# A change to a kernel

A Trainium2 kernel in Tile. Each change is traced through the code before it is run; then its result is given, and at the end why.

## The inputs

From the reference program:

~~~python
D_MODEL = 1024
BATCH = 1
SEQ = 1024
DEPTH = 1
PLE_DIM = 256
D_FF = 2816
SSM_GROUP_CH = 16
SSM_GROUPS = 32
D_SSM = SSM_GROUPS * SSM_GROUP_CH
SSM_STATE = 64
GMLP_HEADS = 8
GMLP_HEAD_DIM = 64
D_GMLP = GMLP_HEADS * GMLP_HEAD_DIM
CHUNK = 128
D_IN = D_SSM + 2 * D_GMLP + 2 * D_MODEL
LN_EPS = 1e-5
DEEPNORM_ALPHA = (2.0 * DEPTH) ** 0.25
DEEPNORM_BETA = (8.0 * DEPTH) ** -0.25
kernel_name = "hybrid_s5_gmlp_macaron_deepnorm"
_first_inputs = setup_inputs
_narrow_inputs = setup_inputs
~~~

The reference program's inputs, by name, type and shape:

~~~text
x: float32 [1, 1024, 1024]
p: float32 [1, 1, 1024, 256]
ffn1_w_in: float32 [1, 1024, 5632]
ffn1_w_out: float32 [1, 2816, 1024]
ln1_g: float32 [1, 1024]
ln1_b: float32 [1, 1024]
mix_w_in: float32 [1, 1024, 3584]
ssm_lambda_re: float32 [1, 32, 64]
ssm_lambda_im: float32 [1, 32, 64]
ssm_log_dt: float32 [1, 32]
ssm_b_re: float32 [1, 32, 64, 16]
ssm_b_im: float32 [1, 32, 64, 16]
ssm_c_re: float32 [1, 32, 16, 64]
ssm_c_im: float32 [1, 32, 16, 64]
ssm_d: float32 [1, 512]
ssm_glu_w: float32 [1, 512, 512]
ssm_glu_b: float32 [1, 512]
gmlp_ln_g: float32 [1, 512]
gmlp_ln_b: float32 [1, 512]
gmlp_w_s: float32 [1, 8, 128, 128]
gmlp_b_s: float32 [1, 8, 128]
up_a: float32 [1, 512, 1024]
up_b: float32 [1, 512, 1024]
mix_w_out: float32 [1, 1024, 1024]
ln2_g: float32 [1, 1024]
ln2_b: float32 [1, 1024]
ffn2_w_in: float32 [1, 1024, 5632]
ffn2_w_out: float32 [1, 2816, 1024]
ln3_g: float32 [1, 1024]
ln3_b: float32 [1, 1024]
ple_w_proj: float32 [1, 256, 1024]
ple_w_gate: float32 [1, 1024, 1024]
~~~

## The kernel

This version passes the check below. Parts that the changes do not touch are left out, as marked.

~~~python
import math
from contextlib import ExitStack
import concourse.bass as bass
import concourse.tile as tile
from concourse import mybir
from concourse.masks import make_identity
from concourse._compat import with_exitstack
F32 = mybir.dt.float32
F32R = mybir.dt.float32r
I32 = mybir.dt.int32
AF = mybir.ActivationFunctionType
ALU = mybir.AluOpType
PSUM = bass.MemoryType.PSUM
DRAM = bass.MemoryType.DRAM
P = 128
T = 1024
D = 1024
NT = T // P
KD = D // P
FF = 2816
NF = FF // P
HT = T // 2
HK = KD // 2
# ... lines 24 to 27 left out
NCK = T // QS
DS = NG * CH
HEADS = 8
HD = 64
CHUNK = 128
EPS = 1e-5
ALPHA = 2.0 ** 0.25
WBUFS = 5
# ... lines 36 to 45 stand in the diff
    nc = tc.nc
    DVE, ACT, POOL, PE = nc.vector, nc.scalar, nc.gpsimd, nc.tensor
    def pool(name, bufs=1, side="left", **kw):
        return tc.tile_pool(name=name, bufs=bufs, side=side, **kw)
    const = ctx.enter_context(pool("const"))
    wraw_p = ctx.enter_context(pool("wraw", RAWBUFS))
    wsp_p = ctx.enter_context(pool("wsp", WBUFS))
    ps = ctx.enter_context(tc.tile_pool(name="ps", bufs=6, space=PSUM))
    pst = ctx.enter_context(tc.tile_pool(name="pst", bufs=2, space=PSUM))
    dram = ctx.enter_context(tc.tile_pool(name="dram", bufs=1, space=DRAM))
    def bank(name):
        return ps.tile([P, 512], F32, name=name, tag="mm")
    def tbank(name):
        return pst.tile([P, 512], F32, name=name, tag="tr")
    def split(hi, lo, src):
        ACT.copy(out=hi, in_=src)
        DVE.tensor_sub(out=lo, in0=src, in1=hi.bitcast(F32))
    pe_us = [0.0]
    put_off = []
    def defer(us, key, fn):
        put_off.append((pe_us[0] + us, key, fn))
# ... lines 67 to 74 left out
    def tick():
        run_due(lambda e: e[0] <= pe_us[0])
    def need_all():
        run_due(lambda e: True)
    def need(*keys):
        run_due(lambda e: e[1] in keys)
    jobs, job_at = [], {}
    made = {}
    def add_job(key, kind, raws):
        job_at[key] = len(jobs)
        jobs.append((key, kind, raws))
    def add_unit(key, pieces):
        add_job(key, "unit", [pieces])
    def cols(w, c0, n):
        return w[:, c0:c0 + n].rearrange("(k p) c -> p k c", p=P)
    w1i, w1o = t["ffn1_w_in"][0], t["ffn1_w_out"][0]
    w2i, w2o = t["ffn2_w_in"][0], t["ffn2_w_out"][0]
# ... lines 92 to 104 stand in the diff
        for si in range(len(sweeps)):
            if si:
                order = order[-WBUFS:] + order[:-WBUFS]
# ... lines 108 to 114 stand in the diff
    for m in range(KD):
        for nm, c0 in (("ga", 3 * DS), ("gb", 3 * DS + D)):
            add_unit((nm, m), [(0, 1024, cols(wm, c0 + m * P, P))])
    for q in range(2):
        add_unit(("gl", q), [(0, 1024, t["ssm_glu_w"][0][q * 256:(q + 1) * 256, :].rearrange("(k p) c -> p k c", p=P))])
# ... lines 120 to 126 stand in the diff
                                      .rearrange("(k p) c -> p k c", p=P))])
        add_unit(("pp", dh), [(0, 1024, wpp[:, dh * 512:(dh + 1) * 512].rearrange("(k p) c -> p k c", p=P))])
    loads = [(ji, pieces) for ji, (_, _, raws) in enumerate(jobs) for pieces in raws]
    first_load, n_loads = [], 0
    for _, _, raws in jobs:
        first_load.append(n_loads)
        n_loads += len(raws)
    loaded, g_loaded = [], {}
    phase = {}
    def load_raws(upto):
        while len(loaded) <= min(upto, len(loads) - 1):
            i = len(loaded)
            ji, pieces = loads[i]
            raw = wraw_p.tile([P, 1024], F32, name=f"wr{i}", tag="raw")
# ... lines 141 to 145 left out
            loaded.append(raw)
    def load_g(ji):
        key, kind, _ = jobs[ji]
        if kind == "out" and ji not in g_loaded and key[0] in phase:
            nm, _, si, f = key
            tts = phase[nm]["sweeps"][si]
            g = phase[nm]["graw"].tile([P, 3 * P], F32, name=f"gr_{nm}_{si}_{f}", tag="graw")
            i = 0
            while i < len(tts):
# ... lines 155 to 157 left out
                nc.sync.dma_start(out=g[:, i * P:(i + n) * P], in_=phase[nm]["g_d"][f][:, tts[i] * P:(tts[i] + n) * P])
# ... lines 159 to 161 left out
    def make_jobs(upto, loading=True):
        while n_made[0] <= min(upto, len(jobs) - 1):
            i = n_made[0]
            key, kind, raws = jobs[i]
            if kind in ("pair", "pre") and kind not in phase or kind == "out" and key[0] not in phase:
                return
            li = first_load[i]
            load_raws(li + len(raws) - 1)
            if kind in ("pair", "pre"):
                bs = pair_tiles(i, phase["pre" if kind == "pre" else "pair"][1])
                if raws:
                    for _ in pair_steps(i, loaded[li], loaded[li + 1], bs):
                        pass
                for b, d in zip(bs, pre_d[key[-1]] if kind == "pre" or not raws else ()):
                    for x in range(2):
                        if kind == "pre":
                            nc.gpsimd.dma_start(out=d[x], in_=b[x].bitcast(F32))
# ... lines 179 to 184 stand in the diff
                w, (o_nm, f) = None, (key[0], key[-1])
                if raws or kind == "out" and order_of(key).index(f) >= WBUFS:
                    w = (wsp_p.tile([P, 1024], F32R, name=f"wh{i}", tag="hi"),
                         wsp_p.tile([P, 1024], F32R, name=f"wl{i}", tag="lo"))
                    on_chip[o_nm, f] = w
                made[key] = on_chip[o_nm, f]
                if raws:
                    split(*w, loaded[li])
# ... lines 193 to 195 left out
                elif w:
                    for x in range(2):
                        nc.sync.dma_start(out=w[x].bitcast(F32), in_=mo_d[f][x])
                if kind == "out":
                    load_g(i)
                    g, ph = g_loaded.pop(i), phase[key[0]]
                    gh = ph["ghl"].tile([P, 3 * P], F32R, name=f"gh{i}", tag="gh")
                    gl = ph["ghl"].tile([P, 3 * P], F32R, name=f"gl{i}", tag="gl")
                    n = len(ph["sweeps"][key[2]]) * P
                    split(gh[:, :n], gl[:, :n], g[:, :n])
                    made[key] += (gh, gl)
            n_made[0] += 1
            upto_l = li + len(raws) - 1 + RAWBUFS
            while loading and len(loaded) <= min(upto_l, len(loads) - 1):
                load_raws(len(loaded))
    order_of = lambda key: out_order[key[0], key[2]]
    pre_d = [[[dram.tile([P, n], F32, name=f"pre{f}_{b}_{x}") for x in range(2)] for b, n in enumerate((1024, 1024, 1024, 512))]
             for f in range(len(PRE_AT))]
    mo_d = [[dram.tile([P, 1024], F32, name=f"mo{f}_{x}") for x in range(2)] for f in range(KD)]
    def pair_tiles(i, sm):
        return [(wsp_p.tile([P, 1024], F32R, name=f"wh{b}{i}", tag="hi"),
                 wsp_p.tile([P, 1024], F32R, name=f"wl{b}{i}", tag="lo")) for b in "ast"] + \
            [(sm.tile([P, 512], F32R, name=f"wh4_{i}", tag="h4"), sm.tile([P, 512], F32R, name=f"wl4_{i}", tag="l4"))]
    def pair_views(bs):
        v = lambda a, o: a[:, o:o + 512].rearrange("p (k c) -> p k c", c=P)
        return {nm: (v(bs[b][0], o), v(bs[b][1], o)) for nm, b, o in
                (("A11", 0, 0), ("A12", 0, 512), ("S1", 1, 0), ("S2", 1, 512), ("S3", 2, 0), ("S4", 2, 512), ("A22", 3, 0))}
    def pair_steps(i, rg, ru, bs):
        sp_ = phase["pair"][0]
        s12 = sp_.tile([P, 1024], F32, name=f"s12_{i}", tag="s")
        s34 = sp_.tile([P, 1024], F32, name=f"s34_{i}", tag="s")
        a11, a12, a21, a22 = rg[:, :512], rg[:, 512:], ru[:, :512], ru[:, 512:]
        s1, s2, s3, s4 = s12[:, :512], s12[:, 512:], s34[:, :512], s34[:, 512:]
        split(*bs[0], rg)
# ... lines 230 to 239 stand in the diff
    def take(key, ahead):
        make_jobs(job_at[key] + ahead)
        return made.pop(key)
    def unit(key, inner):
        hi, lo = take(key, AHEAD)
        v = lambda a: a.rearrange("p (k c) -> p k c", c=inner)
        return v(hi), v(lo)
    ident = const.tile([P, P], F32, name="ident")
    make_identity(nc, ident)
    VEC, n_rows = {}, 2 * CH
    for nm, v in (("lre", t["ssm_lambda_re"][0].rearrange("(t a) p -> t (a p)", a=2)),
                  ("lim", t["ssm_lambda_im"][0].rearrange("(t a) p -> t (a p)", a=2)),
                  *((f"{gb}{i}", t[f"ln{i}_{gb}"][0].rearrange("(k p) -> k p", p=P)) for i in (1, 2, 3) for gb in "gb"),
                  ("bs", t["gmlp_b_s"][0]), ("glu", t["ssm_glu_b"][0].rearrange("(j p) -> j p", p=P))):
        VEC[nm] = (n_rows, v)
        n_rows += v.shape[0]
    vecs = const.tile([P, P], F32, name="vecs")
# ... lines 257 to 264 stand in the diff
        ldt = rows[0:CH, P:P + 2]
        nc.gpsimd.dma_start(out=ldt, in_=t["ssm_log_dt"][0].rearrange("(t a) -> t a", a=2))
        POOL.tensor_copy(out=rows[0:CH, 0:P].rearrange("t (a p) -> t a p", a=2),
                         in_=ldt.unsqueeze(2).to_broadcast([CH, 2, NS]))
        return rows
    def turn_vecs(rows):
        tb = tbank("vecs_t")
        PE.transpose(tb[:, 0:P], rows[:, 0:P], ident)
        ACT.copy(out=vecs, in_=tb[:, 0:P])
    def load_ln(p, g, b, n, nm):
        gt = p.tile([P, n], F32, name=f"lng_{nm}", tag="lng")
        bt = p.tile([P, n], F32, name=f"lnb_{nm}", tag="lnb")
        for i, (w, v) in enumerate(((gt, g), (bt, b))):
            nc.gpsimd.dma_start(out=w, in_=v[0].partition_broadcast(P))
        return gt, bt
    small = ctx.enter_context(pool("small", 3))
    def normalize(y, n, nm):
        nst = n // 512
        st = small.tile([P, 2, 6], F32, name=f"st_{nm}", tag="st")
        for i in range(nst):
            DVE.bn_stats(out=st[:, i, :], in_=y[:, i * 512:(i + 1) * 512])
        mv = small.tile([P, 2], F32, name=f"mv_{nm}", tag="mv")
        DVE.bn_aggr(out=mv, in_=st[:, :nst, :].rearrange("p a b -> p (a b)"))
        r = small.tile([P, 4], F32, name=f"rs_{nm}", tag="rs")
        h, rv, w = r[:, 0:1], r[:, 1:2], r[:, 2:3]
        DVE.tensor_scalar(out=h, in0=mv[:, 1:2], scalar1=EPS, scalar2=0.5, op0=ALU.add, op1=ALU.mult)
        DVE.tensor_scalar(out=rv.bitcast(I32), in0=h.bitcast(I32), scalar1=-0.5,
                          scalar2=float(0x5F3759DF - (1 << 22) - (1 << 31)), op0=ALU.mult, op1=ALU.add)
        for _ in range(3):
            DVE.scalar_tensor_tensor(out=w, in0=rv, scalar=h, in1=rv, op0=ALU.mult, op1=ALU.mult)
            DVE.scalar_tensor_tensor(out=rv, in0=w, scalar=-1.5, in1=rv, op0=ALU.add, op1=ALU.mult)
        DVE.tensor_scalar(out=y, in0=y, scalar1=mv[:, 0:1], scalar2=rv, op0=ALU.subtract, op1=ALU.mult)
    def to_T(src, xh, xl, tt, nm, tmp=None, gbT=None, qs=(0, 1)):
        for q in qs:
            tb = tbank(f"xt_{nm}_{tt}_{q}")
            for i in range(4):
                k = 4 * q + i
                PE.transpose(tb[:, i * P:(i + 1) * P], src[:, k * P:(k + 1) * P], ident)
            if gbT is not None:
                xf = tmp.tile([P, 512], F32, name=f"xf_{nm}_{tt}_{q}", tag="sg")
                for i in range(4):
                    k = 4 * q + i
                    ACT.activation(out=xf[:, i * P:(i + 1) * P], in_=tb[:, i * P:(i + 1) * P], func=AF.Identity,
                                   scale=vec(f"g{gbT}")[:, k:k + 1], bias=vec(f"b{gbT}")[:, k:k + 1])
                tb = xf
            split(xh[:, 4 * q:4 * q + 4, tt * P:(tt + 1) * P], xl[:, 4 * q:4 * q + 4, tt * P:(tt + 1) * P],
                  tb.rearrange("p (k c) -> p k c", c=P))
    halves = {}
    def to_blocks(src, xc, tt, nm, tmp, gbT=None, qs=(0, 1)):
        j, h = tt % 4, tt // 4
        for q in qs:
            tb = tbank(f"xt_{nm}_{tt}_{q}")
            for i in range(4):
                k = 4 * q + i
                PE.transpose(tb[:, i * P:(i + 1) * P], src[:, k * P:(k + 1) * P], ident)
            if q == 0:
                halves[nm, tt] = tmp.tile([P, 1024], F32, name=f"xr_{nm}_{tt}", tag="s")
            xr = halves[nm, tt][:, q * 512:(q + 1) * 512]
            if gbT is None:
# ... lines 324 to 329 left out
            def put(name, x):
                cs = slice(j * P, (j + 1) * P)
                split(xc[name][0][:, :, cs], xc[name][1][:, :, cs], x.rearrange("p (k c) -> p k c", c=P))
            if (h, q) != (1, 0):
                put(("B11", "B21", None, "B22")[2 * h + q], xr)
        if 1 not in qs or h == 0:
            return
        x11, x12, x21, x22 = (halves[nm, j + 4 * h_][:, q_ * 512:(q_ + 1) * 512] for q_ in range(2) for h_ in range(2))
        sub = lambda o, a, b: DVE.tensor_tensor(out=o, in0=a, in1=b, op=ALU.subtract)
        sub(x11, x12, x11)
        put("T1", x11)
        sub(x12, x22, x12)
        sub(x22, x22, x11)
        put("T2", x22)
# ... lines 344 to 361 stand in the diff
            PE.matmul(idle[:, 0:P], lhsT=ident, rhs=ident, start=True, stop=True)
    def mm3(acc, a, b, start, stop):
        (ah, al), (bh, bl) = a, b
        PE.matmul(acc, lhsT=ah, rhs=bh, start=start, stop=False)
        PE.matmul(acc, lhsT=ah, rhs=bl, start=False, stop=False)
        PE.matmul(acc, lhsT=al, rhs=bh, start=False, stop=stop)
        pe_us[0] += 3 * 0.216 * bh.shape[-1] / 512
    def three(acc, terms):
        n = len(terms)
        for i, (a, b) in enumerate(terms):
            tick()
            mm3(acc, a, b, i == 0, i == n - 1)
    def at(w, *ix):
        return w[0][ix], w[1][ix]
    def snake(accs, n, lhs, rhs, done):
        order = list(range(0, n, 2))
        if snaked[0]:
            order.reverse()
        snaked[0] = not snaked[0]
        for q in order:
            for i, acc in enumerate(accs):
                tick()
                for k in (q, q + 1):
                    mm3(acc, lhs(i, k), rhs(k), k == order[0], k == order[-1] + 1)
                if q == order[-1]:
                    done(i, acc)
    snaked = [False]
    def prod(acc, cs, a, b, start, stop):
        for k in range(HK):
            tick()
            (ah, al), (bh, bl) = (x[:, k, :] for x in a), (x[:, k, cs] for x in b)
            for i, (p, q) in enumerate(((ah, bh), (ah, bl), (al, bh))):
                PE.matmul(acc[:, cs], lhsT=p, rhs=q, start=start and k == 0 and i == 0, stop=stop and k == HK - 1 and i == 2,
                          skip_group_check=True)
            pe_us[0] += 3 * 0.233 * bh.shape[-1] / 512
    def hidden(nm, xc, g_d, ep, cut, feed=()):
# ... lines 398 to 400 left out
        for f, cs in [(0, slice(0, cut)), (0, slice(cut, HT))] + [(f, slice(0, HT)) for f in range(1, NF)]:
            if cs.start == 0:
                w, es = take((nm, "h", f), 0), [ep.tile([P, HT], F32, name=f"e{b}_{nm}_{f}", tag=f"e{b}",
                                                        bufs=2 if b < 2 else 1) for b in range(4)]
            b1, b2, b3 = (bank(f"p{b}_{nm}_{f}_{cs.start}") for b in range(3))
            s1, s2, s3, s5 = (e[:, cs] for e in es)
# ... lines 407 to 413 stand in the diff
                prod(acc, cs, w[a], xc[b], start, stop)
            late = bool(feed)
            if not late:
                ahead()
            p(b1, "A11", "B11", True, False)
            ACT.copy(out=s1, in_=b1[:, cs])
            p(b3, "S1", "T1", True, False)
            ACT.copy(out=s5, in_=b3[:, cs])
            p(b1, "S2", "T2", False, False)
# ... lines 423 to 425 left out
            p(b2, "A12", "B21", True, True)
            DVE.tensor_tensor(out=s1, in0=s1, in1=b2[:, cs], op=ALU.add)
            ACT.activation(out=s1, in_=s1, func=AF.Silu)
            p(b1, "S3", "T3", False, False)
            ACT.copy(out=s3, in_=b1[:, cs])
            p(b3, "S4", "B22", False, True)
            DVE.tensor_tensor(out=s2, in0=s2, in1=b3[:, cs], op=ALU.add)
            ACT.activation(out=s2, in_=s2, func=AF.Silu)
            DVE.tensor_tensor(out=s3, in0=s3, in1=s5, op=ALU.add)
            p(b1, "A22", "T4", False, True)
# ... lines 436 to 443 stand in the diff
    def out_phase(nm, n, y_of, after, hook=None):
        sweeps = phase[nm]["sweeps"]
        last = job_at[nm, "o", len(sweeps) - 1, out_order[nm, len(sweeps) - 1][-1]]
        def operands(si, f):
            i = job_at[nm, "o", si, f]
            return take((nm, "o", si, f), min(AHEAD, max(last - i, 0)))
        for si, tts in enumerate(sweeps):
            po = {(tt, dh): bank(f"po_{nm}_{tt}_{dh}") for tt in tts for dh in range(2)}
            order, ops = out_order[nm, si], {}
            tail = 2
            def products(f, i, tt):
                wh, wl, gh, gl = ops[f]
                first, end = f == order[0], f == order[-1]
                c = slice(i * P, (i + 1) * P)
                for dh in range(2):
                    ds_ = slice(dh * 512, (dh + 1) * 512)
                    mm3(po[tt, dh], (gh[:, c], gl[:, c]), (wh[:, ds_], wl[:, ds_]), first, end)
            ys = {}
            for fi, f in enumerate(order[:-tail]):
                ops[f] = operands(si, f)
                for i, tt in enumerate(tts):
                    tick()
                    products(f, i, tt)
                i, r = divmod(fi - (n - tail) // 2, n // 8)
                if r == 0 and 0 <= i < len(tts):
                    ys[tts[i]] = y_of(tts[i])
                if hook is not None:
                    hook(si, fi)
            for f in order[-tail:]:
                ops[f] = operands(si, f)
            if si == len(sweeps) - 1:
                make_jobs(last + 1)
            for i, tt in enumerate(tts):
                for f in order[-tail:]:
                    tick()
                    products(f, i, tt)
                y = ys[tt]
                for dh in range(2):
                    ds_ = slice(dh * 512, (dh + 1) * 512)
# ... lines 483 to 488 stand in the diff
        return phase["pair"][0]
    def blocks_of(p, nm):
# ... lines 491 to 498 stand in the diff
    with pool("xc1", side="right") as xc_p, ExitStack() as hs:
        xc = blocks_of(xc_p, "1")
        xtmp = pair_pools(hs, "f1", 5)
        ep = hs.enter_context(pool("ev1", 2))
        phase["pre"] = None, hs.enter_context(pool("pre"))
        xs = {}
        def load_x(tt):
            xs[tt] = wsp_p.tile([P, D], F32, name=f"xs{tt}", tag="lo" if tt >= 4 else "hi")
            nc.sync.dma_start(out=xs[tt], in_=x_v[tt])
        def x_blocks(j, eng):
            xa, xb = xs.pop(j), xs.pop(j + 4)
            lo, hi = slice(0, 512), slice(512, 1024)
            t13, t24 = (xtmp.tile([P, 1024], F32, name=f"xd{i}_{j}", tag="s") for i in range(2))
            todo = [lambda o=o, p=p, q=q: eng.tensor_tensor(out=o, in0=p, in1=q, op=ALU.subtract) for o, p, q in (
                (t13[:, lo], xb[:, lo], xa[:, lo]),
                (t24[:, lo], xb[:, hi], t13[:, lo]),
                (t13[:, hi], xb[:, hi], xb[:, lo]),
                (t24[:, hi], xa[:, hi], t24[:, lo]))]
            return {"B11": xa[:, lo], "B21": xa[:, hi], "B22": xb[:, hi], "T1": t13[:, lo], "T2": t24[:, lo],
                    "T3": t13[:, hi], "T4": t24[:, hi]}, todo
        def x_T(j, name):
            tb, src = tbank(f"xt_x0_{j}_{name}"), blocks[j][name]
            for i in range(4):
                PE.transpose(tb[:, i * P:(i + 1) * P], src[:, i * P:(i + 1) * P], ident)
            cs = slice(j * P, (j + 1) * P)
            split(xc[name][0][:, :, cs], xc[name][1][:, :, cs], tb.rearrange("p (k c) -> p k c", c=P))
        by_text = ExitStack()
        by_text.enter_context(tc.manual_schedule(engines={nc.sync.engine, nc.scalar.engine, nc.vector.engine}))
        blocks = {}
        use = ("B11", "T1", "T2", "B21", "T3", "B22", "T4")
        for tt in (0, 4):
            load_x(tt)
# ... lines 531 to 537 stand in the diff
        blocks[0], todo = x_blocks(0, DVE)
        for fn in todo:
            fn()
        blocks[1], todo = x_blocks(1, DVE)
        w0 = pair_tiles(0, phase["pair"][1])
        made["f1", "h", 0] = pair_views(w0)
        n_made[0] = 1
        steps = pair_steps(0, loaded[0], loaded[1], w0)
        load_raws(2)
        for tt in (2, 6):
            load_x(tt)
        for i, name in enumerate(use):
            x_T(0, name)
            keep_busy(3)
            if 2 <= i < 6:
                todo[i - 2]()
        next(steps)
        for tt in (3, 7):
# ... lines 556 to 562 stand in the diff
                blocks[j], todo = x_blocks(j, POOL)
                for fn in todo:
                    fn()
        def second(i):
            by_text.close()
            for j in (2, 3):
                x_T(j, use[i])
        defer(60.0, ("vecs",), lambda: turn_vecs(rows))
        hidden("f1", xc, g1_d, ep, 256, [lambda i=i, fn=fn: fn(i) for fn in (first, second) for i in range(7)])
    xt_stack = ExitStack()
    par_p = xt_stack.enter_context(pool("par", side="right"))
    xt_p = xt_stack.enter_context(pool("xt1", side="right"))
    xh = xt_p.tile([P, KD, T], F32R, name="xh")
# ... lines 576 to 585 stand in the diff
    def after1(tt, y):
        def keep():
# ... lines 588 to 608 stand in the diff
                  lambda k: at(us[k // 2], slice(None), k % 2), lambda i, acc: evac(4 * half + i, acc))
    with ExitStack() as mx:
        nat = lambda a, k, tt: a[:, k, tt * P:(tt + 1) * P]
        strided = lambda a, k, s: a[:, k, :].rearrange("p (c s) -> p s c", s=QS)[:, s, :]
        v = z1.tile([P, NT, 512], F32, name="v", tag="z")
        last = {}
        def ev_v(tt, pz):
            ACT.activation(out=v[:, tt, :], in_=pz, func=AF.Gelu_apprx_tanh)
            normalize(v[:, tt, :], 512, f"v_{tt}")
            last["v"] = DVE.tensor_tensor(out=v[:, tt, :], in0=v[:, tt, :], in1=gbv[0], op=ALU.mult)
# ... lines 619 to 625 stand in the diff
        mp = mx.enter_context(pool("mp"))
        sigp = mx.enter_context(pool("sigp", 2))
        wst = mp.tile([P, HEADS, CHUNK], F32, name="wst")
        bst = vec("bs")
        wsn = wraw_p.tile([P, 1024], F32, name="wsn", tag="raw").rearrange("p (h s) -> p h s", s=CHUNK)
# ... lines 631 to 633 left out
        def ws_T(q):
            tb = tbank(f"ws_{q}")
            for i in range(4):
                PE.transpose(tb[:, i * P:(i + 1) * P], wsn[:, 4 * q + i, :], ident)
            ACT.copy(out=wst[:, 4 * q:4 * q + 4, :], in_=tb.rearrange("p (h s) -> p h s", s=CHUNK))
        for q in range(2):
            defer(50.0, ("ws", q), lambda q=q: ws_T(q))
        za = z2.tile([P, NG, QS, CH], F32, name="za", tag="za")
        def ev_a(s, pz):
            last["a"] = ACT.copy(out=za[:, :, QS - 1 - s, :], in_=pz.rearrange("p (g i) -> p g i", i=CH))
        z_block("za", strided, ev_a)
        xg = z2.tile([P, NG, NCK], F32, name="xg", tag="zb")
        def xg_T(q):
            tb = tbank(f"xg_{q}")
            for i in range(4):
                PE.transpose(tb[:, i * P:(i + 1) * P], za[:, 4 * q + i, :, :].rearrange("p s i -> p (s i)"), ident)
            (ACT.copy if q % 2 else DVE.tensor_copy)(out=xg[:, 4 * q:4 * q + 4, :], in_=tb.rearrange("p (g c) -> p g c", c=NCK))
        for q in range(NG // 4):
            defer(3.0 + 1.3 * q, ("xg", q), lambda q=q: xg_T(q))
        u = z2.tile([P, NT, 512], F32, name="u", tag="za")
        z_block("zu", nat, lambda tt, pz: ACT.activation(out=u[:, tt, :], in_=pz, func=AF.Gelu_apprx_tanh))
        need(("ws", 0), ("ws", 1))
        for h in range(HEADS):
            pb = bank(f"pb_{h}")
            pbv = pb.rearrange("p (c d) -> p c d", d=HD)
            uh = u[:, :, h * HD:(h + 1) * HD]
            PE.matmul(pbv, lhsT=wst[:, h, :], rhs=v[:, :, h * HD:(h + 1) * HD], start=True, stop=True)
            DVE.scalar_tensor_tensor(out=uh, in0=pbv, scalar=bst[:, h:h + 1], in1=uh, op0=ALU.add, op1=ALU.mult)
        y = z1.tile([P, QS, DS], F32, name="y", tag="z")
        def gate(m, gi, h):
            nm = ("ga", "gb")[gi]
# ... lines 665 to 685 left out
        for i in range(4 * KD):
            if i % 3 == 0 and i // 3 <= n_slices:
                with ExitStack() as st:
                    for ins in last.values() if i == 0 else ():
                        st.enter_context(tc.issue_after(ins.ins))
                    more = next(slices, None) is not None
# ... lines 692 to 717 left out
        for h in range(2):
            hs = slice(h * 512, (h + 1) * 512)
            for j in range(4):
                pg = bank(f"pglu_{h}_{j}")
                js = slice(j * P, (j + 1) * P)
                three(pg, [((wgl[k // 2][0][:, k % 2, js], wgl[k // 2][1][:, k % 2, js]),
                            (yg["h"][:, k, hs], yg["l"][:, k, hs])) for k in range(4)])
                sg = glp.tile([P, 512], F32, name=f"glu_{h}_{j}", tag=f"glu{j % 2}")
# ... lines 726 to 728 left out
    ya_p = ab_stack.enter_context(pool("ya", side="right"))
    yah = ya_p.tile([P, 4, T], F32R, name="yah")
    yal = ya_p.tile([P, 4, T], F32R, name="yal")
    for h in range(2):
        hs = slice(h * 512, (h + 1) * 512)
# ... lines 734 to 737 left out
    yp = f2_stack.enter_context(pool("y2", 3))
    sp_ = pair_pools(f2_stack, "f2")
    out_pools(out_stack, "mo", PSWEEPS, mix_d, side="left")
    with pool("t2", 2) as tmp:
        need(*[("yb", j) for j in range(8)])
        for m in range(KD):
            w = unit(("up", m), P)
            hh = [slice(h * 512, (h + 1) * 512) for h in range(2)]
            sg = [[tmp.tile([P, 512], F32, name=f"s{nm}_{m}_{h}", tag=tg) for nm, tg in (("ga", "sg"), ("gb", "gf"))]
                  for h in range(2)]
            acc = [[bank(f"p{nm}_{m}_{h}") for nm in ("ua", "ub")] for h in range(2)]
# ... lines 749 to 751 left out
            for gi, (yh, yl) in ((1, (ybh, ybl)), (0, (yah, yal))):
                for h, hs in enumerate(hh):
                    three(acc[h][gi], [(at(w, slice(None), 4 * gi + k), (yh[:, k, hs], yl[:, k, hs])) for k in range(4)])
            for h, hs in enumerate(hh):
                for gi in (1, 0):
                    DVE.tensor_tensor(out=sg[h][gi], in0=sg[h][gi], in1=acc[h][gi], op=ALU.mult)
                DVE.tensor_tensor(out=sg[h][0], in0=sg[h][0], in1=sg[h][1], op=ALU.add)
                nc.gpsimd.dma_start(out=mix_d[m][:, hs], in_=sg[h][0])
    ab_stack.close()
# ... lines 761 to 768 stand in the diff
    hidden("f2", xc, g2_d, ep, 384)
    f2_stack.close()
    xc_stack.close()
    xa = ctx.enter_context(pool("xa3")).tile([P, NT, D], F32, name="xa3")
    xt_p = ctx.enter_context(pool("xt3", side="right"))
    xh = xt_p.tile([P, KD, T], F32R, name="xh3")
# ... lines 775 to 781 stand in the diff
        nc.gpsimd.dma_start(out=y, in_=x2_d[tt])
        DVE.tensor_tensor(out=y, in0=y, in1=gb2[0], op=ALU.mult)
        DVE.tensor_tensor(out=y, in0=y, in1=gb2[1], op=ALU.add)
        return y
    def after3(tt, y):
# ... lines 787 to 794 stand in the diff
        nc.sync.dma_start(out=pr, in_=t["p"][0, 0].rearrange("(n p) d -> p n d", p=P))
        pth = pp_.tile([P, 2, T], F32R, name="pth")
        ptl = pp_.tile([P, 2, T], F32R, name="ptl")
        def p_T(q, k):
            tb = tbank(f"pt_{k}_{q}")
            for i in range(4):
                PE.transpose(tb[:, i * P:(i + 1) * P], pr[:, 4 * q + i, k * P:(k + 1) * P], ident)
            split(pth[:, k, q * 512:(q + 1) * 512], ptl[:, k, q * 512:(q + 1) * 512], tb)
        for q in range(2):
            for k in range(2):
                defer(13.0 + 20.0 * q + 1.5 * k, ("p", q), lambda q=q, k=k: p_T(q, k))
        for dh in range(2):
            ds_ = slice(dh * 512, (dh + 1) * 512)
            us = [unit(("pg", dh, q), 512) for q in range(4)]
            wp = unit(("pp", dh), 512)
            cut = lambda a, tt, k: a[:, k, tt * P:(tt + 1) * P]
            gates = {}
            def embed(t0):
                need(("p", t0 // 4))
                for tt in (t0, t0 + 1):
                    acc, sg = bank(f"ppp_{dh}_{tt}"), gates.pop(tt)
                    three(acc, [((cut(pth, tt, k), cut(ptl, tt, k)), at(wp, slice(None), k)) for k in range(2)])
                    DVE.tensor_tensor(out=sg, in0=sg, in1=acc, op=ALU.mult)
                    DVE.tensor_tensor(out=sg, in0=sg, in1=xa[:, tt, ds_], op=ALU.add)
                    nc.scalar.dma_start(out=out[0, tt * P:(tt + 1) * P, ds_], in_=sg)
            for t0 in range(0, NT, 2):
                def gated(i, acc):
                    sg = plt_p.tile([P, 512], F32, name=f"ple_{dh}_{t0 + i}", tag="sg")
                    ACT.activation(out=sg, in_=acc, func=AF.Sigmoid)
                    gates[t0 + i] = sg
                need(("x", t0), ("x", t0 + 1))
                snake([bank(f"ppg_{dh}_{t0 + i}") for i in range(2)], KD,
                      lambda i, k: (cut(xh, t0 + i, k), cut(xl, t0 + i, k)), lambda k: at(us[k // 2], slice(None), k % 2), gated)
                if t0:
                    embed(t0 - 2)
            embed(NT - 2)
def ssm_params(nc, const, pool, t, ident, tbank, par, early, manual):
    DVE, ACT, POOL, PE = nc.vector, nc.scalar, nc.gpsimd, nc.tensor
    NP_ = NG // 2
    def keep(nm, shape):
        par[nm] = const.tile(shape, F32, name=f"par_{nm}")
        return par[nm]
    with pool("sprm") as sp:
# ... lines 838 to 842 left out
        def tt(op, a, b, o=None):
# ... lines 844 to 858 left out
        add = lambda a, b, o=None: tt(ALU.add, a, b, o)
# ... lines 860 to 914 left out
        tsc(c_, 1.0, ALU.add, o=c_)
# ... lines 916 to 938 left out
        while n < QS:
            shp = [P, NP_, n]
            x1, x2 = big[:, 0, :, 0:n], big[:, 1, :, 0:n]
# ... lines 942 to 983 left out
        DVE.reciprocal(out=den, in_=den)
# ... lines 985 to 1013 left out
def ssm_slices(nc, sp, bank, tbank, par, ident, xg, y, defer, need):
    DVE, ACT, POOL, PE = nc.vector, nc.scalar, nc.gpsimd, nc.tensor
    SL = 2
# ... lines 1017 to 1024 left out
    for sl in range(NG // SG):
        t0 = sl * SL
        tsl = slice(t0, t0 + SL)
        def tmp(nm, n=SL * P):
            return sp.tile([P, n], F32, name=f"ssm_{nm}_{sl}", tag=nm)
        def cmul(eng, or_, oi, ar, ai, br, bi, x1, x2, conj=False):
# ... lines 1031 to 1078 left out
        DVE.tensor_tensor(out=kt[0:CH, :], in0=kt[0:CH, :],
                          in1=dm[:, sl * SG:(sl + 1) * SG, :].rearrange("p g i -> p (g i)"), op=ALU.add)
# ... lines 1081 to 1083 left out
        x1, x2 = tmp("x1"), tmp("x2")
# ... lines 1085 to 1096 left out
        def states(sl=sl, t0=t0, tmp=tmp, e=e, er=er, ei=ei, x1=x1, x2=x2):
# ... lines 1098 to 1118 left out
            y1, y2 = v3(x1)[:, :, c1], v3(x2)[:, :, c1]
# ... lines 1120 to 1161 left out
~~~

## The check

Each version is built for the chip and then run in the instruction-level simulator with its race detector on. The run must end, and the outputs must be finite and agree with the reference within bounds. A version can fail by a data race, a semaphore race, a deadlock, NaN or inf, wrong values, a read of memory that it has not written, or a refusal by the build. The simulator fills memory that was never written with NaN and refuses most reads of bytes that still belong to an earlier tile. Tile gives a tile its slot at its first write; tiles of one tag take their slots in the order in which the code first writes them, while other ready work may be reordered; a deadlock over slots is found when the kernel is built.

## Change 1, to the kernel above

~~~diff
--- before.py
+++ after.py
@@ -36,10 +36,14 @@
 RAWBUFS = 3
 AHEAD = 3
 XC = ("B21", "B22", "T4", "T3", "B11", "T1", "T2")
-SWEEPS = ((0, 1, 2), (3, 4, 5), (6, 7))
 PSWEEPS = ((0, 4, 1), (5, 2, 6), (3, 7))
-PRE_AT = (9, 15)
-LN_US = 13.0
+OUT = (("S1", "T1", False, 1, 1, True, False), ("S4", "B22", True, 0, 1, True, False),
+       ("A12", "B21", False, 0, 0, True, False), ("A11", "B11", False, 0, 0, False, False),
+       ("S2", "T2", True, 0, 1, False, True), ("S3", "T3", True, 1, 1, False, False), ("A22", "T4", True, 1, 0, True, True))
+GX = ("A11", "A12", "A22", "S1", "S2", "S3", "S4")
+NP = NF // 2
+PRE_AT = (8, 14)
+LN2_US = 13.0, 10.0, 8.5
 MAGIC = 12582912.0
 @with_exitstack
 def hybrid_layer(ctx, tc, t, out):
@@ -92,13 +96,22 @@
     wm, wmo = t["mix_w_in"][0], t["mix_w_out"][0]
     upa, upb = t["up_a"][0], t["up_b"][0]
     wpg, wpp = t["ple_w_gate"][0], t["ple_w_proj"][0]
-    def ffn_jobs(nm, w_in, w_out, sweeps):
+    def ffn_jobs(nm, w_in, w_out, g_d):
+        rows = lambda f: w_out[f * P:(f + 1) * P, :]
         for f in range(NF):
             pair = lambda w, f: [[(0, 1024, cols(w, f * P, P))], [(0, 1024, cols(w, FF + f * P, P))]]
             if nm == "f1" and f in PRE_AT:
                 add_job(("pre", PRE_AT.index(f)), "pre", pair(w2i, PRE_AT.index(f)))
+            if f % 2:
+                add_job((nm, "ws", f // 2), "wsum", [[(0, 1024, rows(f - 1))], [(0, 1024, rows(f))]])
             add_job((nm, "h", f), "pair", [] if nm == "f2" and f < len(PRE_AT) else pair(w_in, f))
-        out_jobs(nm, w_out, NF, sweeps)
+        for p, (a, b, *_) in enumerate(OUT):
+            for i in range(NP):
+                y, x = {"T1": (0, 0), "T3": (0, 1), "T4": (1, 0), "T2": (1, 1)}.get(b, (int(b[1]) - 1, int(b[2:] or 0) - 1))
+                w = wt_d[nm][i][y] if b[0] == "T" else rows(2 * i + y)
+                add_unit((nm, "s", p, i), [(0, 512, w[:, x * 512:(x + 1) * 512]), (512, 512, g_d[i][a])])
+    g1_d, g2_d = ([{x: dram.tile([P, HT], F32, name=f"g_{nm}_{i}_{x}") for x in GX} for i in range(NP)] for nm in ("f1", "f2"))
+    wt_d = {nm: [[dram.tile([P, D], F32, name=f"wt_{nm}_{i}_{y}") for y in range(2)] for i in range(NP)] for nm in ("f1", "f2")}
     out_order = {}
     def out_jobs(nm, w_out, n, sweeps):
         order = list(range(n))
@@ -108,7 +121,7 @@
             out_order[nm, si] = order
             for i, f in enumerate(order):
                 add_job((nm, "o", si, f), "out", [] if si and (i < WBUFS or nm == "mo") else [[(0, 1024, w_out[f * P:(f + 1) * P, :])]])
-    ffn_jobs("f1", w1i, w1o, SWEEPS)
+    ffn_jobs("f1", w1i, w1o, g1_d)
     for nm, c0 in (("zv", 2 * DS), ("za", 0), ("zu", DS)):
         for q in range(4):
             add_unit((nm, q), [(0, 1024, wm[q * 256:(q + 1) * 256, c0:c0 + 512].rearrange("(k p) c -> p k c", p=P))])
@@ -120,7 +133,7 @@
     for m in range(KD):
         add_unit(("up", m), [(0, 512, cols(upa, m * P, P)), (512, 512, cols(upb, m * P, P))])
     out_jobs("mo", wmo, KD, PSWEEPS)
-    ffn_jobs("f2", w2i, w2o, SWEEPS)
+    ffn_jobs("f2", w2i, w2o, g2_d)
     for dh in range(2):
         for q in range(4):
             add_unit(("pg", dh, q), [(0, 1024, wpg[q * 256:(q + 1) * 256, dh * 512:(dh + 1) * 512]
@@ -179,6 +192,12 @@
                         else:
                             nc.sync.dma_start(out=b[x].bitcast(F32), in_=d[x])
                 made[key] = pair_views(bs)
+            elif kind == "wsum":
+                (b11, b12), (b21, b22) = ((r[:, :512], r[:, 512:]) for r in loaded[li:li + 2])
+                for o, x, y in ((b11, b12, b11), (b12, b22, b12), (b22, b22, b11), (b21, b21, b22)):
+                    DVE.tensor_tensor(out=o, in0=x, in1=y, op=ALU.subtract)
+                for y in range(2):
+                    nc.gpsimd.dma_start(out=wt_d[key[0]][key[2]][y], in_=loaded[li + y])
             else:
                 for j in range(i, min(i + RAWBUFS, len(jobs))):
                     load_g(j)
@@ -230,10 +249,12 @@
         yield
         DVE.tensor_tensor(out=s1, in0=a21, in1=a22, op=ALU.add)
         DVE.tensor_tensor(out=s2, in0=s1, in1=a11, op=ALU.subtract)
+        yield
         split(*bs[1], s12)
         yield
         DVE.tensor_tensor(out=s3, in0=a11, in1=a21, op=ALU.subtract)
         DVE.tensor_tensor(out=s4, in0=a12, in1=s2, op=ALU.subtract)
+        yield
         split(*bs[2], s34)
         yield
         split(*bs[3], a22)
@@ -257,8 +278,8 @@
     def vec(nm):
         o, v = VEC[nm]
         return vecs[:, o:o + v.shape[0]]
-    def load_vecs():
-        rows = const.tile([P, P + 2], F32, name="rows")
+    def load_vecs(p):
+        rows = p.tile([P, HT], F32, name="rows", tag="e4", bufs=1)
         POOL.memset(rows[:, 0:P], 0.0)
         for o, v in VEC.values():
             nc.gpsimd.dma_start(out=rows[o:o + v.shape[0], 0:P], in_=v)
@@ -344,18 +365,22 @@
         put("T3", x12)
         sub(x21, x21, x22)
         put("T4", x21)
-    def norm_tile(y, tt, nm, transposed, keep, wait=0.0, ln_us=LN_US):
-        def first():
-            normalize(y, D, f"{nm}_{tt}")
-            defer(ln_us + wait / 2, ("x", tt), lambda: transposed((0,)))
+    def norm_tile(y, tt, nm, transposed, keep, t0, t1, wait=0.0):
         def rest():
             transposed((1,))
             keep()
         if wait:
-            defer(wait, ("x", tt), first)
+            defer(wait, ("n", tt), lambda: normalize(y, D, f"{nm}_{tt}"))
         else:
-            first()
-        defer(wait * 1.5 + ln_us + 1.9 + (4.0 if wait else 0.0), ("x", tt), rest)
+            normalize(y, D, f"{nm}_{tt}")
+        defer(t0, ("x", tt), lambda: transposed((0,)))
+        defer(t1, ("x", tt), rest)
+    def norm_half(y, tt, *a):
+        h, j = divmod(tt, 4)
+        if h:
+            norm_tile(y, tt, *a, 9.0 + 6.5 * j, 11.5 + 6.5 * j)
+        else:
+            norm_tile(y, tt, *a, 17.0 + 11.0 * j, 21.0 + 11.0 * j, 3.0 + 11.0 * j)
     def keep_busy(n):
         idle = bank("idle")
         for _ in range(n):
@@ -407,7 +432,7 @@
             need(*[("x", 4 * h + j) for j in range(cs.start // P, cs.stop // P) for h in range(2)])
             def ahead():
                 if cs.stop == HT:
-                    make_jobs(job_at[nm, "h", f + 1] if f + 1 < NF else job_at[nm, "h", f] + 1)
+                    make_jobs(job_at[nm, "h", f + 1] if f + 1 < NF else job_at[nm, "h", f] + 2)
             def p(acc, a, b, start, stop):
                 if feed:
                     feed.pop(0)()
@@ -436,8 +461,21 @@
             DVE.scalar_tensor_tensor(out=s1, in0=s1, scalar=0.5, in1=b1[:, cs], op0=ALU.mult, op1=ALU.mult)
             DVE.scalar_tensor_tensor(out=s2, in0=s2, scalar=0.5, in1=s3, op0=ALU.mult, op1=ALU.mult)
             if cs.stop == HT:
-                for h in range(2):
-                    nc.gpsimd.dma_start(out=g_d[f][:, h * HT:(h + 1) * HT], in_=es[h])
+                def put(x, g):
+                    nc.gpsimd.dma_start(out=g_d[f // 2][x], in_=g)
+                def total(x, o, a, b, op):
+                    DVE.tensor_tensor(out=o, in0=a, in1=b, op=op)
+                    put(x, o)
+                put("A12" if f % 2 else "A11", es[0])
+                if f % 2 == 0:
+                    a11, a21 = es[:2]
+                else:
+                    put("A22", es[1])
+                    ss = [ep.tile([P, HT], F32, name=f"g{b}_{nm}_{f}", tag=f"e{b}", bufs=1) for b in (2, 3, 4)]
+                    total("S1", ss[0], a21, es[1], ALU.add)
+                    total("S2", ss[1], ss[0], a11, ALU.subtract)
+                    total("S3", a21, a11, a21, ALU.subtract)
+                    total("S4", ss[2], es[0], ss[1], ALU.subtract)
     def out_pools(es, nm, sweeps, g_d, bufs=3, side="right"):
         phase[nm] = dict(sweeps=sweeps, g_d=g_d, graw=es.enter_context(pool(f"graw_{nm}", 3, side=side)),
                          ghl=es.enter_context(pool(f"ghl_{nm}", bufs, side=side)))
@@ -483,6 +521,37 @@
                     DVE.scalar_tensor_tensor(out=y[:, ds_], in0=y[:, ds_], scalar=ALPHA, in1=po[tt, dh],
                                              op0=ALU.mult, op1=ALU.add)
                 after(tt, y)
+    def out_strassen(nm, y_of, after, hook=None):
+        last = job_at[nm, "s", len(OUT) - 1, NP - 1]
+        ys, count = {}, 0
+        for p, (_, _, more, h, dh, fresh, end) in enumerate(OUT):
+            if not more:
+                acc = [bank(f"po_{nm}_{p}_{t}") for t in range(4)]
+            for g in ((0, 1),) + tuple((i,) for i in range(2, NP - 2)) + ((NP - 2, NP - 1),):
+                ops = [take((nm, "s", p, i), max(min(AHEAD, last - job_at[nm, "s", p, i]), 0)) for i in g]
+                for t in range(4):
+                    tick()
+                    for i, (hi, lo) in zip(g, ops):
+                        c = slice(512 + t * P, 512 + (t + 1) * P)
+                        for k, (a, b) in enumerate(((hi, hi), (hi, lo), (lo, hi))):
+                            PE.matmul(acc[t], lhsT=a[:, c], rhs=b[:, :512], start=not more and i == 0 and k == 0,
+                                      stop=i == NP - 1 and k == 2, skip_group_check=True)
+                        pe_us[0] += 3 * 0.233
+                    if g[-1] == NP - 1:
+                        tt, ds_ = 4 * h + t, slice(dh * 512, (dh + 1) * 512)
+                        y = ys[tt][:, ds_]
+                        if fresh:
+                            DVE.scalar_tensor_tensor(out=y, in0=y, scalar=ALPHA, in1=acc[t], op0=ALU.mult, op1=ALU.add)
+                        else:
+                            DVE.tensor_tensor(out=y, in0=y, in1=acc[t], op=ALU.add)
+                        if end:
+                            after(tt, ys[tt])
+                count += len(g)
+                if count % 2 and len(ys) < NT and count > 2:
+                    tt = (len(ys) + 4) % NT
+                    ys[tt] = y_of(tt)
+                if hook is not None:
+                    hook(count)
     def pair_pools(es, nm, bufs=3):
         phase["pair"] = es.enter_context(pool(f"sp_{nm}", bufs)), es.enter_context(pool(f"sm_{nm}", 1))
         es.callback(phase.pop, "pair")
@@ -491,8 +560,7 @@
         return {x: [p.tile([P, HK, HT], F32R, name=f"{x}{hl}_{nm}") for hl in "hl"] for x in XC}
     par = {}
     x_v = t["x"][0].rearrange("(n p) d -> n p d", p=P)
-    g1_d, g2_d, mix_d = ([dram.tile([P, T], F32, name=f"{nm}_{f}") for f in range(n)]
-                         for nm, n in (("g1_d", NF), ("g2_d", NF), ("mix_d", KD)))
+    mix_d = [dram.tile([P, T], F32, name=f"mix_d_{f}") for f in range(KD)]
     x1_d = dram.tile([NT, P, D], F32, name="x1_d")
     x2_d = dram.tile([NT, P, D], F32, name="x2_d")
     y_stack, out_stack = ExitStack(), ExitStack()
@@ -531,7 +599,7 @@
         load_raws(1)
         for tt in (1, 5):
             load_x(tt)
-        rows = load_vecs()
+        rows = load_vecs(ep)
         warm = const.tile([P, 1], F32, name="warm")
         ACT.activation(out=warm, in_=ident[:, 0:1], func=AF.Silu)
         keep_busy(14)
@@ -556,7 +624,7 @@
             load_x(tt)
         def first(i):
             x_T(1, use[i])
-            if i in (1, 3, 5):
+            if i != 4:
                 next(steps, None)
             if i in (4, 6):
                 j = i // 2
@@ -576,10 +644,7 @@
     xl = xt_p.tile([P, KD, T], F32R, name="xl")
     def store(x_d):
         return lambda tt: lambda y: nc.gpsimd.dma_start(out=x_d[tt], in_=y)
-    def norms(nm, gb, transposed, keep):
-        return lambda tt, y: norm_tile(y, tt, nm, gb, transposed, keep(tt))
-    out_pools(out_stack, "f1", SWEEPS, g1_d, 5)
-    yp = y_stack.enter_context(pool("y1", 3, side="right"))
+    yp = y_stack.enter_context(pool("y1", NT, side="right"))
     tmp = y_stack.enter_context(pool("t1", 2, side="right"))
     gb = load_ln(y_stack.enter_context(pool("ln1", side="right")), t["ln1_g"], t["ln1_b"], D, "1")
     prm = ssm_params(nc, par_p, pool, t, ident, tbank, par, (vec("lre"), vec("lim"), vecs[:, 0:CH]), lambda: tc.manual_schedule(engines={POOL.engine}))
@@ -588,21 +653,27 @@
             POOL.tensor_tensor(out=y, in0=y, in1=gb[0], op=ALU.mult)
             POOL.tensor_tensor(out=y, in0=y, in1=gb[1], op=ALU.add)
             nc.gpsimd.dma_start(out=x1_d[tt], in_=y)
-        norm_tile(y, tt, "x1", lambda qs: to_T(y, xh, xl, tt, "x1", tmp, 1, qs), keep, 6.0 * (tt % 3 + 1) if tt < 6 else 0)
+        norm_half(y, tt, "x1", lambda qs: to_T(y, xh, xl, tt, "x1", tmp, 1, qs), keep)
     def y_load(p, nm, src):
         def load(tt):
             y = p.tile([P, D], F32, name=f"y_{nm}_{tt}", tag="y")
             nc.gpsimd.dma_start(out=y, in_=src(tt))
             return y
         return load
-    out_phase("f1", NF, y_load(yp, "1", lambda tt: x_v[tt]), after1,
-              lambda si, f: next(prm, None) if f >= 2 else None)
+    out_strassen("f1", y_load(yp, "1", lambda tt: x_v[tt]), after1, lambda n: next(prm, None) if n % 2 == 0 else None)
     sig_d = dram.tile([KD, 2, P, 2, 512], F32, name="sig_d")
     slots_stack = ExitStack()
     z1 = slots_stack.enter_context(pool("z1"))
-    def z_block(nm, lhs, evac):
+    def z_block(nm, lhs, evac, by_tile=False):
         us = [unit((nm, q), 512) for q in range(4)]
         for half in range(2):
+            if half and by_tile:
+                for tt in range(4, 8):
+                    need(("x", tt))
+                    acc = bank(f"p{nm}_{tt}")
+                    snake([acc], KD, lambda i, k: (lhs(xh, k, tt), lhs(xl, k, tt)), lambda k: at(us[k // 2], slice(None), k % 2),
+                          lambda i, acc: evac(tt, acc))
+                break
             need(*[("x", 4 * half + i) for i in range(4)])
             accs = [bank(f"p{nm}_{4 * half + i}") for i in range(4)]
             snake(accs, KD, lambda i, k: (lhs(xh, k, 4 * half + i), lhs(xl, k, 4 * half + i)),
@@ -619,7 +690,7 @@
             last["p"] = POOL.tensor_tensor(out=v[:, tt, :], in0=v[:, tt, :], in1=gbv[1], op=ALU.add)
         with pool("lnv", side="right") as lnp:
             gbv = load_ln(lnp, t["gmlp_ln_g"], t["gmlp_ln_b"], 512, "v")
-            z_block("zv", nat, ev_v)
+            z_block("zv", nat, ev_v, True)
         y_stack.close()
         out_stack.close()
         z2 = slots_stack.enter_context(pool("z2"))
@@ -761,8 +832,9 @@
     xc_stack = ExitStack()
     xc = blocks_of(xc_stack.enter_context(pool("xc2", side="right")), "2")
     def after2(tt, y):
+        us = LN2_US[[tt in ts for ts in PSWEEPS].index(True)]
         norm_tile(y, tt, "x2", lambda qs: to_blocks(y, xc, tt, "x2", sp_, 2, qs),
-                  lambda: nc.gpsimd.dma_start(out=x2_d[tt], in_=y), ln_us=10.0 if tt in PSWEEPS[1] else LN_US)
+                  lambda: nc.gpsimd.dma_start(out=x2_d[tt], in_=y), us, us + 1.9)
     out_phase("mo", KD, y_load(yp, "2", lambda tt: x1_d[tt]), after2)
     out_stack.close()
     ep = f2_stack.enter_context(pool("ev2", 2))
@@ -775,7 +847,6 @@
     xl = xt_p.tile([P, KD, T], F32R, name="xl3")
     tmp = ctx.enter_context(pool("t3", 2, side="right"))
     gb3 = load_ln(ctx.enter_context(pool("ln3", side="right")), t["ln3_g"], t["ln3_b"], D, "3")
-    out_pools(out_stack, "f2", SWEEPS, g2_d, 5)
     gb2 = load_ln(out_stack.enter_context(pool("ln2", side="right")), t["ln2_g"], t["ln2_b"], D, "2")
     def x2(tt):
         y = xa[:, tt, :]
@@ -787,8 +858,8 @@
         def keep():
             POOL.tensor_tensor(out=y, in0=y, in1=gb3[0], op=ALU.mult)
             POOL.tensor_tensor(out=y, in0=y, in1=gb3[1], op=ALU.add)
-        norm_tile(y, tt, "x3", lambda qs: to_T(y, xh, xl, tt, "x3", tmp, 3, qs), keep, 6.0 * (tt % 3 + 1) if tt < 6 else 0)
-    out_phase("f2", NF, x2, after3)
+        norm_half(y, tt, "x3", lambda qs: to_T(y, xh, xl, tt, "x3", tmp, 3, qs), keep)
+    out_strassen("f2", x2, after3)
     out_stack.close()
     with pool("pl") as pp_, pool("plt", 5) as plt_p:
         pr = pp_.tile([P, NT, 256], F32, name="pr")
~~~

### Trace

1. The diff, in order.
- Constants: `OUT`, `GX`, `NP = 11`, `PRE_AT = (8, 14)`, `LN2_US`.
- `ffn_jobs`: adds `wsum` jobs and 77 "s" units per FFN. DRAM tiles `g1_d`/`g2_d` (7 x 11) and `wt_d` (11 x 2) appear.
- `make_jobs`: a `wsum` branch, in place on two raws, stored to `wt_d`.
- `pair_steps`: two more yields. `load_vecs(p)`: `rows` moves to tag `e4` of `ev1`.
- `norm_tile`/`norm_half`: new deferral times and key ("n", tt).
- `hidden`: stores A11, A12, A22, S1..S4, of these S1, S2 and S4 through tags e2, e3, e4.
- `out_strassen`: 4-bank accumulators on tag "mm". `y1` grows to 8 buffers, the graw/ghl pools of both FFNs go, and `z_block` gains `by_tile`.

2. Weight sums. Even rows give b11|b12, odd rows b21|b22. The four subtractions give b11 = B12-B11 = T1, b12 = B22-B12 = T3, b22 = B22-T1 = T2, b21 = B21-T2 = T4 with its sign turned. Each reads what it needs before it is overwritten: T3 uses the old b12 and T1 was already taken. The map T1 (0,0), T3 (0,1), T4 (1,0), T2 (1,1) matches the stored halves.

3. Activation sums. `es[0]`/`es[1]` are the token halves; even f is the first inner block. S1 = A21+A22, S2 = S1-A11, S3 = A11-A21 in place after S1 read a21, S4 = A12-S2. All four blocks live at odd f, and e0/e1 have two slots. A21 itself is never listed in `OUT`.

4. `OUT` by hand. p0 gives P5 to (h1,dh1). p1 gives P5+P3 to (h0,dh1). p2 gives P2 and p3 gives P1 to (h0,dh0). p4 adds P1+P6 to (h0,dh1), totalling P1+P6+P5+P3. p5 adds P1+P6+P7 to (h1,dh1), on top of P5. p6 gives P1+P6+P7+A22(B21-T2) to (h1,dh0). These are the four products. ALPHA is applied once per quarter; `end` falls at p4 and p6, when both halves of a row are complete.

5. PSUM. `start` is set only where `not more and i == 0 and k == 0`, one group per bank. Does p1 after `stop=True` still accumulate? The Trainium skill's PSUM page says last_mm leaves the bits set and that a synchronised read inside a group is allowed. Three sets of four banks pass through six slots; p2's third and fourth banks wait for the p1 reads, which depend on nothing from p2.

6. `ys`. Groups are (0,1), 2..8, (9,10), so counts in p0 are 2,3,...,9,11. Loads happen at 3,5,7,9 for tiles 4,5,6,7, before group (9,10) uses them. Count 11 loads tile 0; 13, 15, 17 load 1, 2, 3; p1 ends needing 0..3. No KeyError.

7. Raws and weight slots. At f=20 `make_jobs` has traced wsum 10 and h21, then prefetches "s" 0..2, whose S1 was stored at f=1,3,5. At f=21 it makes s0 and s1 and prefetches up to s4, stored by f=9. wsp holds 3 tiles for h21 plus 2, which is 5. Taking units 0 and 1 makes 0..4; unit 5 is made at i=2, after 0 and 1 were read. At (9,10) units 12 and 13 reuse 7 and 8, already traced. Each wsum raw's slot goes to li+3 or li+4 after its DMA out is traced.

8. First block under manual order. Segments are split0; s1,s2; split1; s3,s4; split2; split3. One `next` comes before and six in `first` (i = 0,1,2,3,5,6). split1 runs at i=1 before S1, split2 at i=3 before S3, split3 at i=5 before A22. `s34` is first written at i=2 and takes the slot of xd0_0, whose x_T(0) readers precede it. wl_t at i=3 waits for xs5, read by the B22 transpose of i=5; that needs the "tr" slot of i=3, whose split comes earlier in the text. No cycle.

9. Does `rows` in tag `e4` with one buffer deadlock? `turn_vecs` is deferred 60.0; one f costs 7 x 4 x 0.699 = 19.6, so it is traced in f=3, while `ss[2]` is first written at the end of f=1 (39.1). S4 must wait for the release of `rows`, and through ss[1] in e3 the f=2 copy to `s5` waits too. The transpose needs only `rows`, `ident` and a "tr" slot, whose earlier users are x_T tiles of f=0. PE is outside the manual region and this is ready work that may go ahead of the stalled matmuls. Nothing it needs lies behind S4. A stall at most. f2 has no `rows`.

10. Space in f1 hidden, in bytes: xc1 114688, wsp 40960, wraw 12288, sp 20480, sm 4096, pre 4096, ev1 7 x 2048 = 14336, sum 210944. ident, vecs and warm about 1056, small 384: 212384 against about 212,800. f2 hidden swaps 8192 of sp and 4096 of pre for y2's 12288, the same total. It fits by about 400 bytes, as far as visible. In the f1 out phase, y1 32768 replaces 12288+4608+15360 = 32256 while const loses `rows`.

11. Norm order. Could `need(("x", tt))` run a transpose before the ("n", tt) normalize? Half 0 is queued at the end of p4, at most 36 ahead. p5 and p6 give 2 x 30.8 = 61.5, so ticks run every "n" first. Half 1 normalizes at once. after2 passes no wait, and tile j still precedes j+4.

12. `by_tile`: snake with one bank, start at `order[0]`, stop at `order[-1] + 1`, tt used at once. `keep` goes with the ("x", tt) entries, all run before `y_stack.close()`.

13. The `prm` hook now fires 4+5+4+5+4+5+4 = 31 times against 54 before. Whether ssm_params has at most 31 steps lies in left-out lines; nothing printed shows it left unfinished. How load_raws places a 2-D 512-column piece is also left out; 3-D 512 pieces and 2-D full rows already go through it.

14. Weighing: algebra, slots, PSUM starts and deferred keys all close. The riskiest new access is the S4 write to `e4` over `rows`, closed by `defer(60.0, ("vecs",), ...)` being independent ready PE work. What remains is the hook count and the thin space margin. The forecast is a pass.

Verdict before the run: it passes the check (chance of passing: 80 in 100).

### Result

The version deadlocked.

~~~text
DeadlockException: Deadlock detected!
Tile wh4_5_1083 (needed by I-1097, InstTensorCopy from kernel.py::65) is waiting for a slot of tag 'h4' of pool 'sm_f1' (bufs=1); all of that tag's slots are held by wh4_3_932.
Tile g4_f1_1_1051 (needed by I-1058, InstTensorTensor from kernel.py::467) is waiting for a slot of tag 'e4' of pool 'ev1' (bufs=1); all of that tag's slots are held by rows_366.
Tile e3_f1_2_1063 (needed by I-1128, InstTensorCopy from kernel.py::446) is waiting for a slot of tag 'e3' of pool 'ev1' (bufs=1); all of that tag's slots are held by g3_f1_1_1050.
Tile whs6_1208 (needed by I-1220, InstTensorCopy from kernel.py::65) is waiting for a slot of tag 'hi' of pool 'wsp' (bufs=5); all of that tag's slots are held by wha5_1077, wha6_1206, whs5_1079, wht3_930, wht5_1081.
Tile wr15_1228 (needed by I-1229, InstDMACopy from kernel.py::158) is waiting for a slot of tag 'raw' of pool 'wraw' (bufs=3); all of that tag's slots are held by wr11_1073, wr13_1099, wr14_1101.
If the tiles on a line above must be live at the same time, raise bufs= for their tag or give some of them another tag.
  line 1229, in kernel: with _tile.TileContext(nc) as tc, tc.manual_schedule(engines={nc.tensor.engine}):
~~~

## Trying a fix

The message's `e4` line has `g4_f1_1_1051` waiting for `rows_366`. Step 9 saw this wait but took PE to be outside manual order; the message's last line puts PE under `tc.manual_schedule`. One f costs 28 x 0.699 = 19.6, so S4 of f=1 comes at 39.1 and `turn_vecs`, deferred by 60.0, in f=3. S4 must also read `g3_f1_1_1050` before `e3_f1_2_1063` can be written. That copy to `s5` must precede the "S4" product of f=2 in the same bank, and PE cannot pass it to reach the transpose that frees `rows`. Moving `rows` to tag `e4` set this off. The last reader must precede f=2 in PE order. Deferring it less keeps the saved space; returning `rows` to `const` would take more than the remaining margin.

~~~diff
--- before.py
+++ after.py
@@ -636,5 +636,5 @@
             for j in (2, 3):
                 x_T(j, use[i])
-        defer(60.0, ("vecs",), lambda: turn_vecs(rows))
+        defer(30.0, ("vecs",), lambda: turn_vecs(rows))
         hidden("f1", xc, g1_d, ep, 256, [lambda i=i, fn=fn: fn(i) for fn in (first, second) for i in range(7)])
     xt_stack = ExitStack()
~~~

At 30.0 the transpose falls in f=1, after the fourteen `feed` calls of f=0 and before S4 at 39.1. It then needs only loaded `rows`, `ident` and a "tr" slot whose users are earlier, so `e4` is freed without any work of f=2. No space is added. The other four lines should follow from the blocked PE. The left-out steps of `ssm_params`, against 31 hook calls, and the thin space margin remain as risks. Chance of passing: 80 in 100.

The patched version passed the check.

The run confirms that the earlier transpose removes the deadlock, and that the space margin and the hook count hold in this check; the patched version was not run on a chip. The patch cures the fault and gives up no part of the change, though `rows` must be loaded sooner. "The last reader must precede f=2 in PE order" is too strict: preceding f=2's `p(b3, "S4", "B22", False, True)` is enough.

## Why change 1 failed

The deciding rule is PE in text order, and it comes from the message: the only reader that frees a slot must not stand on PE behind work that waits for that slot. Before the change `rows` had its own place in `const`, so a late transpose held back no sum of `hidden`. The shorter deferral makes the order itself sound.

On a chip. The build stops while the instructions are being ordered, so no program exists and nothing reaches a chip.

The trace in hindsight. Step 9 reached the exact place and then closed it wrongly: "PE is outside the manual region and this is ready work that may go ahead of the stalled matmuls." The printed `by_text` region names sync, scalar and vector, and the step took freedom for PE from that absence. Its numbers recount correctly. It speaks of stalled matmuls but does not name the link from the copy to `s5` through `b3` to the S4 x B22 product.

The printed code gives a strong hint of text order: `defer`, `tick` and `pe_us` exist to place PE work between matmuls by its position in the text. The enclosing PE region itself is printed only in the message. "Nothing it needs lies behind S4" is true of operands and false of the queue, so "A stall at most" is false too. Step 14 repeats the error by calling the deferral the line that closes the risk. The recounts in steps 4, 10 and 13 hold, and the patched version passed with the same sums, space and hook calls.

To carry over. When a tile moves into a tag shared with loop tiles, find its last reader, convert any deferral into a loop trip, and check that on an engine in text order this reader comes before any work that must wait for the tile that takes its slot. Where a kernel positions PE work by a time count, treat PE as running in text order unless the code shows otherwise.
